# A change to a kernel

A Trainium2 kernel in raw Bass. Each change is traced through the code before it is run; then its result is given, and at the end why.

## The inputs

From the reference program:

~~~python
D_MODEL = 1024
BATCH = 1
SEQ = 512
DEPTH = 2
GLA_HEADS = 4
GLA_DK = 64
GLA_DV = 128
GLA_GATE_RANK = 16
GLA_GATE_TEMP = 16.0
GLA_CHUNK = 64
NSA_HEADS = 8
NSA_KV_GROUPS = 2
NSA_HPG = NSA_HEADS // NSA_KV_GROUPS
NSA_DH = 64
NSA_CMP_BLOCK = 32
NSA_CMP_STRIDE = 16
NSA_CMP_HIDDEN = 128
NSA_SEL_BLOCK = 64
NSA_TOPN = 16
NSA_WINDOW = 512
NSA_QBLOCK = 128
NSA_BRANCHES = 3
SGU_WIDTH = 2 * D_MODEL
SGU_GROUPS = 8
SGU_CHUNK = 128
FFN_HIDDEN = 4 * D_MODEL
NORM_EPS = 1e-6
NEG_BIG = -1e30
POS_BIG = 1e30
EVEN_PROJ_SIZES = (GLA_HEADS * GLA_DK, GLA_HEADS * GLA_DK, GLA_HEADS * GLA_DV, GLA_GATE_RANK, GLA_HEADS * GLA_DV, NSA_HEADS * NSA_DH, NSA_KV_GROUPS * NSA_DH, NSA_KV_GROUPS * NSA_DH, NSA_KV_GROUPS * NSA_DH, NSA_KV_GROUPS * NSA_DH, NSA_KV_GROUPS * NSA_DH, NSA_KV_GROUPS * NSA_DH, NSA_HEADS * NSA_BRANCHES)
EVEN_PROJ_WIDTH = sum(EVEN_PROJ_SIZES)
EVEN_MIX_WIDTH = GLA_HEADS * GLA_DV + NSA_HEADS * NSA_DH
DEPTH_2 = 1
GRID_W = 64
HEAD_DIM = 64
def setup_inputs(seed=0):
    out = dict(first_inputs(seed))
    for name, value in second_inputs(seed + 1).items():
        if name != "x":
            out[name + "_2"] = value
    return out
def setup_inputs(seed=0):
    import zlib
    import numpy as np
    out = dict(_drawn_inputs(seed))
    spreads = {}
    factors = {'nsa_gate_b': 4.689,
     'o_ln_g': 3.8,
     'o_ln_b': 22.564,
     'ln0_b_2': 2.8,
     'b_in_2': 8.0,
     'na_rpb_2': 42.814,
     'swa_sink_2': 64.0,
     'b_out_2': 3.355,
     'ln1_b_2': 2.782,
     'b_ff1_2': 6.871,
     'b_ff2_2': 3.332,
     'ln2_b_2': 2.795}
    for name, (base, spread) in spreads.items():
        noise = np.random.default_rng([zlib.crc32(name.encode()), seed]).standard_normal(out[name].shape)
        drawn = base * np.exp(spread * noise) if base else spread * noise
        out[name] = jnp.asarray(drawn.astype(out[name].dtype))
    for name, factor in factors.items():
        out[name] = (out[name] * factor).astype(out[name].dtype)
    return out
~~~

## The kernel

This version passes the check below. Parts that the changes do not touch are left out, as marked.

~~~python
from contextlib import ExitStack
import numpy as np
import concourse.bass as bass
from concourse import mybir
F32 = mybir.dt.float32
F32R = mybir.dt.float32r
BF16 = mybir.dt.bfloat16
ACT = mybir.ActivationFunctionType
ALU = mybir.AluOpType
AX = mybir.AxisListType
P = 128
T = 512
# ... lines 13 to 32 left out
STAGES = [("mix0_in", 23), ("mix0_gla", 4), ("mix0_nsa", 4), ("ffn0", 64), ("sgu_in", 32), ("sgu_out", 16), ("ffn1", 64),
          ("mix2_in", 18), ("mix2_gate", 16), ("mix2_branch", 8),
          ("mix2_out", 8), ("ffn2", 64)]
# ... lines 36 to 109 left out
LED = ("mix0_in", "ffn0", "ffn1", "mix2_in", "ffn2")
# ... lines 111 to 122 left out
TAIL_AT = {"ffn0": 4, "sgu_out": 6, "ffn1": 7, "mix2_out": 9, "ffn2": 11}
# ... lines 124 to 169 left out
def build(nc, stream, x, vec, con, rope, cmp_pos, cmp_w1, cmp_w2, gate_w, w_s, b_s, rpb, mask, out, stop=None):
    with ExitStack() as ctx:
# ... lines 172 to 299 left out
        def pe_free_bank(pe, bank, n, more=0):
# ... lines 301 to 307 left out
        def pe_panel(pe, n, operand, ready=None, more=0, free_more=0, blocks=range(KC), bank=None, free=True,
                     last=True, start=True, stop=True, split=True, looped=False):
            if free:
                pe_free(pe, n, free_more)
            if split:
# ... lines 313 to 315 left out
            for i, k in enumerate(blocks):
                if ready is not None:
                    pe.wait_ge(ready[0], ready[1] + k + 1)
# ... lines 319 to 359 left out
        STEPS = ([("rs", 0), ("step", 0), ("out", 0), ("step", 1), ("step", 2), ("out", 1), ("step", 3),
                  ("out", 2), ("out", 3), ("step", 4), ("step", 5), ("split", 2), ("step", 6), ("split", 3),
                  ("step", 7), ("last", 0), ("split", 4)],
                 [("rs", 1)] + [("step", k) for k in range(8)] + [("last", 1), ("split", 5), ("split", 6)])
        def tail_base(name):
            return BASE[name] + dict(STAGES)[name] - 4, TAIL_AT[name]
        def pe_tail(pe, name, operand, after, inside=lambda s, q, k: None):
# ... lines 367 to 387 left out
        def pe_quad(pe, name, ready, after):
            n0 = BASE[name]
            for s in range(2):
                for k in range(KC):
# ... lines 392 to 396 left out
                    hi_ready, lo_ready = ready(s, k)
# ... lines 398 to 427 left out
        def quad_out(eng, name, c):
            if c < 3:
                eng.wait_ge(sem("quad_done"), 3 * LED.index(name) + c + 1)
# ... lines 431 to 438 left out
        def dve_tail(dve, name, s, p, dst):
            n0, t0 = tail_base(name)
            if s == 0:
                dve.wait_ge(sem("tail_a"), t0 + p + 1)
            else:
                dve.wait_ge(panel_done, n0 + 2 * p + 2)
            src = ps[p if s else 4 + p][:, :].rearrange("p (c t) -> p c t", c=2)
            two = dst[:, 4 + 2 * p:6 + 2 * p, half(s)]
            ins = nc.vector.tensor_tensor(two, two, src, ALU.add)
            if s == 0:
                ins.then_inc(sem("tail_out"), 1)
            else:
                ins.then_inc(taken["dve"], 2)
# ... lines 452 to 517 left out
                        dve_post_add(dve, r, s, i)
                        if i >= 1:
                            lo(s, i - 1)
                    elif what == "last":
                        lo(s, KC - 1)
                    elif what == "out":
                        out(1, i)
                    else:
                        dve_split(dve, BASE[name] + i - AHEAD)
        def act_boundary(act, r, name, g_pre, square):
            def hi(s, k):
                act.wait_ge(sem("h_ready"), 16 * r + 8 * s + k + 1)
                nc.scalar.activation(xa[:, k, 0, half(s)], h[:, k, half(s)], ACT.Copy, scale=col("norm_g", g_pre * KC + k))\
                    .then_inc(sem("pre_hi"), 1)
            def split(q):
                act_split(act, BASE[name] + q - AHEAD)
            split(0)
            split(1)
            for q in range(4):
                square(0, q)
            act_post_sd(act, r, 0)
            hi(0, 0)
            square(1, 0)
            hi(0, 1)
            hi(0, 2)
            square(1, 1)
            hi(0, 3)
            square(1, 2)
            square(1, 3)
            split(2)
            hi(0, 4)
            hi(0, 5)
            act_post_sd(act, r, 1)
            split(3)
            hi(0, 6)
            hi(0, 7)
            split(4)
            for k in range(KC):
                hi(1, k)
            split(5)
            split(6)
        def pre_ready(name):
            return lambda s, k: tuple((sem(part), PRE_AT[name] + 8 * s + k + 1) for part in ("pre_hi", "pre_lo"))
        def dve_pre_lo(dve, g, k):
            dve.wait_ge(sem("pre_hi"), k + 1)
            nc.vector.scalar_tensor_tensor(out=xa[:, k, 1], in0=h[:, k], scalar=col("norm_g", g * KC + k),
                                           in1=xa[:, k, 0].bitcast(F32), op0=ALU.mult, op1=ALU.subtract)\
                .then_inc(sem("pre_lo"), 1)
        def act_pre(act, g, k):
            nc.scalar.activation(xa[:, k, 0], h[:, k], ACT.Copy, scale=col("norm_g", g * KC + k))\
                .then_inc(sem("pre_hi"), 1)
        def dve_squares(dve, i, beside):
            for k in range(1, KC):
                dve.wait_ge(sem("sq_ready"), 8 * i + k + 1)
                if k > 1:
                    dve.wait_ge(sem("sq_summed"), 8 * i + k)
                nc.vector.tensor_tensor(part[:, :], sq[:, 0] if k == 1 else part[:, :], sq[:, k % 2], ALU.add)\
                    .then_inc(sem("sq_summed"), 2 if k == 1 else 1)
                beside(k)
        def act_items(act, name, dst, src, n=KC, first=0):
            for k in range(n):
                act_item(act, ITEM[name] + k, dst[:, first + k], src(ITEM[name] + k))
        def pool_items(pool, name, dst, src, n=KC, first=0):
            for k in range(n):
                pool_item(pool, ITEM[name] + k, dst[:, first + k], src(ITEM[name] + k))
        def tile(i):
            return xf[:, i % 4]
        def pool_mean_full(pool, m, src, ready):
            for k in range(1, 4):
                pool.wait_ge(*ready(k))
                if k > 1:
                    pool.wait_ge(sem("mean_part"), MEAN_PART[m] + k - 1)
                nc.gpsimd.tensor_tensor(part[:, :], src[:, 0] if k == 1 else part[:, :], src[:, k], ALU.add)\
                    .then_inc(sem("mean_part"), 1)
        def pe_mean(pe, m, s, src, ready):
            if m > 0:
                pe.wait_ge(sem("mean_part"), MEAN_PART[m] + 3)
                nc.tensor.matmul(ps[2 - 2 * s][:, half(s)], mean_w, part[:, half(s)], start=True, stop=False)
            for k in range(0 if m == 0 else 4, KC):
                pe.wait_ge(*ready(k))
                mm = nc.tensor.matmul(ps[2 - 2 * s][:, half(s)], mean_w, src[:, k, half(s)], start=(m == 0 and k == 0),
                                      stop=k == KC - 1)
            mm.then_inc(sem("mean_summed"), 1)
        def dve_centre(dve, m, s, k, src):
            if k == 0:
                dve.wait_ge(sem("mean_summed"), 2 * m + s + 1)
            nc.vector.tensor_tensor(h[:, k, half(s)], src[:, k, half(s)], ps[2 - 2 * s][:, half(s)], ALU.subtract)\
                .then_inc(sem("centred"), 1)
        def pool_base_sum(pool):
            pool.wait_ge(sem("h_ready"), 48)
            for k in range(1, KC):
                if k > 1:
                    pool.wait_ge(sem("base_sum"), k - 1)
                nc.gpsimd.tensor_tensor(spare[:, :], h[:, 0] if k == 1 else spare[:, :], h[:, k], ALU.add)\
                    .then_inc(sem("base_sum"), 1)
        def pe_base_mean(pe):
            pe.wait_ge(sem("base_sum"), KC - 1)
            nc.tensor.matmul(ps[5][:, :], mean_w, spare[:, :], start=True, stop=True).then_inc(sem("base_mean"), 1)
        def dve_base_centre(dve, k):
            dve.wait_ge(sem("base_mean"), 1)
            dve.wait_ge(sem("sq_ready"), 8 * 2 + KC)
            nc.vector.tensor_tensor(h[:, k], h[:, k], ps[5][:, :], ALU.subtract).then_inc(sem("base_centred"), 1)
        def acc_final(s, k):
            n0, t0 = tail_base("ffn1")
            if k < 4:
                return taken["dve"], READS["dve"][n0 - 4 + k + 1]
            if s == 0:
                return sem("tail_out"), t0 + k // 2 - 1
            return taken["dve"], READS["dve"][n0 + 2 * (k // 2) - 2]
        def pe_gain_mean(pe, s, blocks):
            if blocks[0] == 4:
                pe.wait_ge(sem("gain"), 1)
                pe.wait_ge(*acc_final(s, 4))
                pe.wait_ge(sem("gain_part"), 7)
                nc.tensor.matmul(ps[2 - 2 * s][:, half(s)], mean_w, spare[:, half(s)], start=True, stop=False)
            for k in blocks:
                pe.wait_ge(*acc_final(s, k))
                mm = nc.tensor.matmul(ps[2 - 2 * s][:, half(s)], stat[:, GAIN, k:k + 1].to_broadcast([P, P]),
                                      acc[:, k, half(s)], start=False, stop=k == KC - 1)
                if k == KC - 1:
                    mm.then_inc(sem("mean_summed"), 1)
        def pool_gain_part(pool, k):
            pool.wait_ge(*acc_final(0, k))
            gain = col("norm_g", 7 * KC + k).to_broadcast([P, T])
            if k == 0:
                pool.wait_ge(sem("base_mean"), 1)
                nc.gpsimd.tensor_tensor(spare[:, :], acc[:, 0], gain, ALU.mult).then_inc(sem("gain_part"), 1)
                return
            pool.wait_ge(sem("gain_part"), 2 * k - 1)
            nc.gpsimd.tensor_tensor(gained[:, :], acc[:, k], gain, ALU.mult).then_inc(sem("gain_part"), 1)
            pool.wait_ge(sem("gain_part"), 2 * k)
            nc.gpsimd.tensor_tensor(spare[:, :], spare[:, :], gained[:, :], ALU.add).then_inc(sem("gain_part"), 1)
        def act_scale_sd(act, s):
            act.wait_ge(sem("post_summed"), 2 * 3 + s + 1)
            nc.scalar.activation(rs[:, half(s)], ps[6 + s][:, half(s)], ACT.Sqrt).then_inc(sem("post_sd"), 1)
            act.wait_ge(sem("post_sd"), 2 * 3 + s + 1)
            nc.scalar.activation(lneps[:, half(s)], rs[:, half(s)], ACT.Square, scale=ROOT8_LN).then_inc(sem("eps_sq"), 1)
        def dve_gain(dve, s, k):
            if k == 0:
                dve.wait_ge(sem("mean_summed"), s + 1)
            dve.wait_ge(sem("post_sq"), 8 * 3 + (k + 1 if k < 4 else 4 + 2 * s + k // 2 - 1))
            nc.vector.scalar_tensor_tensor(out=acc[:, k, half(s)], in0=acc[:, k, half(s)], scalar=col("norm_g", 7 * KC + k),
                                           in1=ps[2 - 2 * s][:, half(s)], op0=ALU.mult, op1=ALU.subtract)\
                .then_inc(sem("gained"), 1)
        def dve_base_scale(dve, s, k):
            if k == 0:
                dve.wait_ge(sem("post_sd"), 2 * 3 + s + 1)
                dve.wait_ge(sem("base_centred"), KC)
            nc.vector.tensor_tensor(h[:, k, half(s)], h[:, k, half(s)], rs[:, half(s)], ALU.mult)\
                .then_inc(sem("base_scaled"), 1)
        def dve_join(dve, s, k):
            dve.wait_ge(sem("base_scaled"), 8 * s + k + 1)
            dve.wait_ge(sem("gained"), 8 * s + k + 1)
            nc.vector.tensor_tensor(h[:, k, half(s)], h[:, k, half(s)], acc[:, k, half(s)], ALU.add)\
# ... lines 672 to 710 left out
        FFNS = ("ffn0", "ffn1", "ffn2")
        def pe_ffn(pe, s, ready, after, squares=None, tail=None, inside=lambda s, q, k: None):
            base = BASE[s]
            u0 = 4 * KC * FFNS.index(s)
            pe_quad(pe, s, ready, after)
# ... lines 716 to 737 left out
        def act_ffn(act, s, bias=None, r=None, squares=None):
            base = BASE[s]
            u0 = 4 * KC * FFNS.index(s)
# ... lines 741 to 753 left out
            for j in range(2 * KC):
# ... lines 755 to 757 left out
                if s == "ffn2" and j < KC:
# ... lines 759 to 782 left out
        def dve_ffn(dve, s):
            base = BASE[s]
            u0 = 4 * KC * FFNS.index(s)
# ... lines 786 to 792 left out
            def gather(g, j):
# ... lines 794 to 796 left out
                if g is first and s != "ffn2":
# ... lines 798 to 1119 left out
        def _(pool):
# ... lines 1121 to 1222 left out
            pool_ln(2, "ffn2", acc, False)
        @block.tensor
        def _(pe):
# ... lines 1226 to 1429 left out
            def beside_nsa(i):
# ... lines 1431 to 1456 left out
                if i in OUT_AT:
                    cmp_output(OUT_AT.index(i))
# ... lines 1459 to 1594 left out
                        pe.wait_ge(lo_done, n + 1)
                    for k in range(KC):
                        for w, xx in ((0, 0), (0, 1), (1, 0)):
                            mm = nc.tensor.matmul(ps[0 if s else 4][:, half(c)].rearrange("p (t d) -> p t d", t=2),
                                                  ring[:, SLOT[n], w, k * P:(k + 1) * P], y_block(KC * i + k, xx, 2 * s, 2),
                                                  start=(i == 0 and k == 0 and w == 0 and xx == 0),
                                                  stop=(i == 1 and k == KC - 1 and w == 1))
                    if s == 1:
                        mm.then_inc(panel_done, 1)
                        if q == 0:
                            pe_post(pe, 2, 0)
                    elif q == 3:
                        mm.then_inc(sem("tail_a"), 1)
            def tail3(s, q):
                if (s, q) == (0, 3):
                    pe_gain_mean(pe, 0, (4, 5))
                if (s, q) == (1, 0):
                    pe_post(pe, 3, 0)
            def inside3(s, q, k):
                if (s, q, k) == (1, 0, 3):
                    pe_gain_mean(pe, 0, (6, 7))
            pe_ffn(pe, "ffn1", pre_ready("ffn1"), sums(2)[1], 2, tail3, inside3)
            pe_var(pe, 0, 0, lnsq)
            pe_gain_mean(pe, 1, range(4, KC))
            pe_post(pe, 3, 1)
            def quad0(s, k):
                if s == 0 and k in (5, 6):
                    pe_var(pe, 0, 1, lnsq, range(4 * k - 20, 4 * k - 16))
            pe_quad(pe, "mix2_in", ln_ready(0), quad0)
            for i in range(5, 12):
                n = M2 + i
                pe_panel(pe, n, xa)
                if n - 1 in VT:
                    pe_value(pe, n - 1)
            pe_blocks(pe, M2 + 12, range(0, 2), xa)
            pe_value(pe, M2 + 11)
            G2 = BASE["mix2_gate"]
            def beside_na(i):
                if i == 1:
                    pe.wait_ge(sem("v_done"), 10)
                if i < NA_UNITS:
                    pe_blocks(pe, M2 + 12, [b for b in blocks_beside(i, 6, NA_UNITS) if b >= 2], xa)
                elif i < NA_UNITS + SWA_UNITS:
                    pe_blocks(pe, G2, blocks_beside(i - NA_UNITS, 12, SWA_UNITS), xa)
                for c in range(6):
                    if NA_END[c] + 1 != i:
                        continue
                    if c == 5:
                        pe.wait_ge(sem("rope_out"), 5)
                        pe_value(pe, M2 + 17)
                        continue
                    pe.wait_ge(taken["act"], READS["act"][M2 + 13 + c])
                    if c >= 1:
                        pe.wait_ge(sem("rope_out"), c)
                    nc.tensor.matmul(ps[3][:, :], cons[:, CON["rot"]:CON["rot"] + P], rtmp[:, c % 2],
                                     start=True, stop=True).then_inc(sem("rope_turn"), 1)
                if i == NA_UNITS - 1:
                    pe.wait_ge(sem("rope_out"), 5)
                if i == NA_UNITS + 1:
                    pe.wait_ge(sem("v_done"), 15)
            pe_attention(pe, U_NA, NU, (a_p, a_pt), beside_na)
            for j in range(12, 16):
                pe_panel(pe, G2 + j, xa)
            for c in range(KC):
                n = BASE["mix2_branch"] + c
                pe_panel(pe, n, xb, (sem("o_lo"), 0) if c == 0 else None, blocks=range(4), last=False)
                if c >= 2:
                    pe.wait_ge(sem("branch_taken"), c - 1)
                pe_panel(pe, n, xb, (sem("o_lo"), 0) if c == 0 else None, blocks=range(4, 8), free=False,
                         bank=ps[6 + c % 2])
            for k in range(4):
                pe_panel(pe, BASE["mix2_out"] + k, xs, item_ready("mixed") if k == 0 else None)
            def pe_ln(m, name, src):
                n0, t0 = tail_base(name)
# ... lines 1669 to 1675 stand in the diff
                        pe_mean(pe, m, 1, src, lambda i: (taken["dve"], READS["dve"][n0 + 2 * (i // 2) - 2]))
                    if s == 0 and k == 5:
                        pe_var(pe, m, 1, xfh)
                return tail, quad
            tail, quad = pe_ln(1, "mix2_out", h)
            pe_tail(pe, "mix2_out", xs, tail)
            pe_ffn(pe, "ffn2", ln_ready(1), quad, None, pe_ln(2, "ffn2", acc)[0])
            pe_mean(pe, 2, 1, acc, lambda k: (taken["dve"], READS["dve"][BASE["ffn2"] + 60 + 2 * (k // 2) - 2]))
            pe_var(pe, 2, 1, xfh)
        @block.scalar
        def _(act):
            chain = Chain(act, "act_chain")
            act.wait_ge(sem("warm"), 1)
            nc.scalar.activation(rs[:, 0:2], spare[:, 0:2], ACT.Copy)
            act.wait_ge(sem("first_in"), 16)
            nc.scalar.activation(ring[:, 0, 0, 0:T], raw[:, 0, 1, 0:T], ACT.Copy).then_inc(sem("first_hi"), 1)
            act.wait_ge(sem("vecs_in"), 16)
            for k in range(KC):
                if k in (2, 4, 6):
                    act_split(act, k // 2 - AHEAD)
                act.wait_ge(sem(f"x_in{k}"), 16)
                act_pre(act, 0, k)
                if k == 0:
                    act.wait_ge(landed[0], 16)
                    nc.scalar.activation(ring[:, 0, 0, T:2 * T], raw[:, 0, 1, T:2 * T], ACT.Copy).then_inc(hi_done, 1)
            for k in range(KC):
                act_square(act, 0, k, h[:, k])
            act_split(act, M0 + 1)
            nc.scalar.activation(rs[:, 0:2], spare[:, 0:2], ACT.Sqrt)
            act.wait_ge(sem("cons_in"), 16)
            act.wait_ge(sem("x_summed"), 1)
            nc.scalar.activation(stat[:, 15, 0:TB], ps[2][:, 0:TB], ACT.Sqrt, bias=con_col("eps6"))
            nc.scalar.activation(ps[7][:, :], ps[7][:, :], ACT.Sqrt, bias=con_col("eps6")).then_inc(sem("pre_sd"), 1)
            def copy_out(n, dst, func=ACT.Copy, **kw):
                act.wait_ge(panel_done, n + 1)
                return nc.scalar.activation(dst, ps[BANK[n]][:, :], func, **kw).then_inc(taken["act"], 1)
            def gla_gates(p):
                act.wait_ge(sem("gla_gate"), p + 1)
                chain(nc.scalar.activation(g_b[:, p], ps[4 + p][:, :], ACT.Identity, bias=col("gla_b", p)))
                chain(nc.scalar.activation(g_t[:, p], g_b[:, p], ACT.Abs))
            def gla_logs():
                for p in range(2):
                    chain(nc.scalar.activation(g_t[:, p], g_t[:, p], ACT.Exp, scale=-1.0))
                for p in range(2):
                    nc.scalar.activation(g_t[:, p], g_t[:, p], ACT.Ln, bias=con_col("one")).then_inc(sem("gla_ln"), 1)
            def gla_exps(p):
                act.wait_ge(sem("gla_cum"), p + 1)
                nc.scalar.activation(xf[:, 2 + p], g_b[:, p], ACT.Exp)
                nc.scalar.activation(xf[:, p], g_b[:, p], ACT.Exp, scale=-1.0)
                act.wait_ge(sem("gla_diff"), p + 1)
                nc.scalar.activation(g_t[:, p], g_t[:, p], ACT.Exp).then_inc(sem("gla_exp"), 1)
            def gla_keys_out(p):
                act.wait_ge(sem("gla_zero"), 1)
                act.wait_ge(sem("gla_kturn"), p + 1)
                for odd in range(2):
                    r = slice(HD * odd, HD * odd + HD)
                    nc.scalar.activation(g_ke[r, p, :, odd], ps[4 + p][r, :].rearrange("p (t d) -> p t d", t=TB),
                                         ACT.Copy).then_inc(sem("gla_ke"), 1)
            def gla_scores_out(hd):
                act.wait_ge(sem("gla_scores"), hd + 1)
                for odd in range(2):
                    r = slice(HD * odd, HD * odd + HD)
                    src = ps[4 + hd][r, :].rearrange("p (t d) -> p t d", t=TB)[:, :, HD * odd:HD * odd + HD]
                    nc.scalar.activation(g_at[r, hd, :, HD * odd:HD * odd + HD], src, ACT.Copy)\
                        .then_inc(sem("gla_scores_out"), 1)
            def gla_out(t):
                for odd in range(2):
                    bank = ps[(6 if t % 2 else 4) + odd]
                    act.wait_ge(sem("gla_out"), 2 * t + odd + 1)
                    dst = g_o[:, t].rearrange("p (q o d) -> p q o d", q=2, o=2)[:, :, odd]
                    nc.scalar.activation(dst, bank[:, 0:256].rearrange("p (q d) -> p q d", q=2), ACT.Copy)\
                        .then_inc(sem("gla_out_taken"), 1)
            for i in range(21):
                n = M0 + i
# ... lines 1750 to 1930 left out
            def split_to(name, q):
                act_split(act, BASE[name] + q - AHEAD)
            split_to("mix2_in", 0)
            split_to("mix2_in", 1)
# ... lines 1935 to 1940 left out
            split_to("mix2_in", 2)
            act_post_square(act, 3, "ffn1", 1, 1)
            split_to("mix2_in", 3)
            act_var_sd(act, 0, 0)
            for k in range(KC):
                act_ln_out(act, 0, 0, k, "ln0_b")
                if k == 1:
                    act_scale_sd(act, 1)
            for k in range(KC):
                act_var_square(act, 0, 1, k, lnsq)
            split_to("mix2_in", 4)
            act_var_sd(act, 0, 1)
            for k in range(KC):
                act_ln_out(act, 0, 1, k, "ln0_b")
            for q in (5, 6):
                split_to("mix2_in", q)
            for i in range(12):
                n = M2 + i
                if i >= 4:
                    act_split(act, n)
                b = col("b_in", i)
                if i < 4:
                    quad_out(act, "mix2_in", i)
                    nc.scalar.activation(by_piece(a_q[:, i]), by_row(ps[BANK[n]][:, :]), ACT.Identity,
                                         bias=bqa[:, i:i + 1], scale=HD ** -0.5).then_inc(taken["act"], 1)
                elif i < 8:
                    act.wait_ge(panel_done, n + 1)
                    for q in range(2):
                        dst = a_k[:, i - 4].rearrange("p (q e r c) -> p q r e c", q=2, e=4, r=NA_ROWS)[:, q]
                        keys = ps[BANK[n]][:, :].rearrange("p (r e q c) -> p q r e c", r=NA_ROWS, e=4, q=2)[:, q]
                        ins = nc.scalar.activation(dst, keys, ACT.Identity, bias=b)
                    ins.then_inc(taken["act"], 1)
                else:
                    act_value(act, n, b)
            def beside(i, first, count, take):
                units = NA_UNITS if count == 6 else SWA_UNITS
                if 0 <= i < units:
                    for b in blocks_beside(i, count, units):
                        if b % KC == 0 and take is None:
                            act_split(act, first + b // KC)
                        if b % KC == KC - 1 and take is not None:
                            take(b // KC)
            def split_na(i):
                beside(i, M2 + 12, 6, None)
                beside(i - NA_UNITS, BASE["mix2_gate"], 12, None)
            def take_swa(c):
                b = col("b_in", 12 + c)
                if c == 5:
                    act_value(act, M2 + 17, b)
                    return
                if c >= 2:
                    act.wait_ge(sem("rope_out"), c - 1)
                copy_out(M2 + 12 + c, rtmp[:, c % 2], ACT.Identity, bias=b)
            def take_gate(j):
                copy_out(BASE["mix2_gate"] + j, sig[:, j], ACT.Identity, bias=col("b_in", 18 + KC * (j % 2) + j // 2))
            def sigmoid(j):
                act.wait_ge(taken["act"], READS["act"][BASE["mix2_gate"] + j + 1])
                nc.scalar.activation(sig[:, j], sig[:, j], ACT.Sigmoid).then_inc(sem("sig_ready"), 1)
            def beside_na(i):
                beside(i, M2 + 12, 6, take_swa)
                beside(i - NA_UNITS, BASE["mix2_gate"], 12, take_gate)
            act_table(ACT.Exp)
            act_attention(act, U_NA, NU, (a_p, a_pt), split_na, beside_na, out_heads)
            act_table(ACT.Sigmoid)
            for j in range(12, 16):
                act_split(act, BASE["mix2_gate"] + j)
                take_gate(j)
                sigmoid(j - 12)
            for c in range(KC):
                act_split(act, BASE["mix2_branch"] + c)
                for j in range(2 * c + 4, min(2 * c + 6, 2 * KC)):
                    sigmoid(j)
                act_item(act, ITEM["mixed"] + c, xs[:, c], tile(ITEM["mixed"] + c))
            act_table(ACT.Sqrt)
            for k in range(5):
                act_split(act, BASE["mix2_out"] + k)
            split_to("ffn2", 0)
# ... lines 2018 to 2028 stand in the diff
            act_var_sd(act, 1, 1)
            for k in range(KC):
                act_ln_out(act, 1, 1, k, "ln1_b")
            for q in (5, 6):
                split_to("ffn2", q)
            act_ffn(act, "ffn2", "b_ff1")
            for s in range(2):
                for k in range(KC):
                    act_var_square(act, 2, s, k, xfh)
                act_var_sd(act, 2, s)
                for k in range(KC):
                    act.wait_ge(sem("normed"), 16 * 2 + 8 * s + k + 1)
                    nc.scalar.activation(h[:, k, half(s)], h[:, k, half(s)], ACT.Identity, bias=col("ln2_b", k))\
                        .then_inc(sem("y_ready"), 1)
        @block.vector
        def _(dve):
            chain = Chain(dve, "dve_chain")
            nc.vector.memset(spare[:, :], 1.0).then_inc(sem("warm"), 1)
            dve.wait_ge(sem("first_hi"), 1)
            nc.vector.tensor_tensor(ring[:, 0, 1, 0:T], raw[:, 0, 1, 0:T], ring[:, 0, 0, 0:T].bitcast(F32),
                                    ALU.subtract).then_inc(sem("first_lo"), 1)
            dve.wait_ge(sem("vecs_in"), 16)
            for k in range(KC):
                dve_pre_lo(dve, 0, k)
                if k == 0:
                    dve.wait_ge(hi_done, 1)
                    nc.vector.tensor_tensor(ring[:, 0, 1, T:2 * T], raw[:, 0, 1, T:2 * T], ring[:, 0, 0, T:2 * T].bitcast(F32),
                                            ALU.subtract).then_inc(lo_done, 1)
                if k in (1, 3, 5):
                    dve_split(dve, k // 2 + 1 - AHEAD)
            dve_squares(dve, 0, lambda k: None)
            dve_split(dve, M0 + 1)
            nc.vector.tensor_scalar(stat[:, 8, 4:12], vecs[:, VEC["sink"]:VEC["sink"] + 8], -1.0, None, ALU.mult)
            chain(nc.vector.tensor_scalar(bqa[:, :], vecs[:, VEC["b_in"]:VEC["b_in"] + 4], HD ** -0.5, None,
                                          ALU.mult))
            dve.wait_ge(sem("cons_in"), 16)
            dve.wait_ge(sem("pre_sd"), 1)
            nc.vector.reciprocal(stat[:, 15, TB:2 * TB], stat[:, 15, 0:TB])
            chain(nc.vector.reciprocal(rs[:, :], ps[7][:, :]))
            def gla_decay(p):
                dve.wait_ge(sem("gla_ln"), p + 1)
                chain(nc.vector.scalar_tensor_tensor(out=g_b[:, p], in0=g_b[:, p], scalar=0.0, in1=g_t[:, p],
                                                     op0=ALU.min, op1=ALU.subtract))
                chain(nc.vector.tensor_scalar(g_t[:, p], g_b[:, p], 1.0 / 16.0, None, ALU.mult))
                nc.vector.tensor_tensor_scan(g_b[:, p], cons[:, CON["scan"]:CON["scan"] + T], g_t[:, p], 0.0,
                                             ALU.mult, ALU.add).then_inc(sem("gla_cum"), 1)
                dve.wait_ge(sem("gla_cum"), p + 1)
                bc = g_b[:, p].rearrange("p (c i) -> p c i", i=GLA_CHUNK)
                nc.vector.tensor_tensor(g_t[:, p].rearrange("p (c i) -> p c i", i=GLA_CHUNK),
                                        bc[:, :, GLA_CHUNK - 1:GLA_CHUNK].to_broadcast([P, 2 * TB, GLA_CHUNK]), bc,
                                        ALU.subtract).then_inc(sem("gla_diff"), 1)
            def gla_scale(p):
                dve.wait_ge(sem("gla_exp"), p + 1)
                dve.wait_ge(taken["dve"], 5)
                nc.vector.tensor_tensor(g_t[:, p], g_t[:, p], g_k[:, p], ALU.mult).then_inc(sem("gla_kend"), 1)
                nc.vector.tensor_copy(stat[:, 2 + p, 0:8], xf[:, 2 + p, GLA_CHUNK - 1::GLA_CHUNK])
                dve.wait_ge(sem("gla_kend"), p + 1)
                nc.vector.tensor_tensor(g_q[:, p], g_q[:, p], xf[:, 2 + p], ALU.mult)
                nc.vector.tensor_tensor(g_k[:, p], g_k[:, p], xf[:, p], ALU.mult).then_inc(sem("gla_kt"), 1)
            def gla_step(c):
                dve.wait_ge(sem("gla_ds"), c + 1)
                if c == 0:
                    nc.vector.memset(g_s[:, 0], 0.0)
                    dve.wait_ge(sem("gla_kt"), 2)
                else:
                    dve.wait_ge(sem("gla_state"), c)
                for p in range(2):
                    for odd in range(2):
                        r = slice(HD * odd, HD * odd + HD)
                        src = ps[4 + c % 2][r, (2 * p + odd) * P:(2 * p + odd + 1) * P]
                        if c == 0:
                            ins = nc.vector.tensor_copy(g_s[r, 1, p], src)
                        else:
# ... lines 2102 to 2274 left out
            def beside_nsa(i):
# ... lines 2276 to 2289 left out
                if i in OUT_AT:
                    cmp_add(OUT_AT.index(i))
# ... lines 2292 to 2335 left out
            def out_tail(name):
                return lambda s, q: dve_tail(dve, name, s, q // 2, acc) if q % 2 else None
# ... lines 2338 to 2432 left out
            def split_to(name, q):
                dve_split(dve, BASE[name] + q - AHEAD)
# ... lines 2435 to 2440 left out
            split_to("mix2_in", 0)
            split_to("mix2_in", 1)
            for p in range(2):
                dve_tail(dve, "ffn1", 0, p, acc)
# ... lines 2445 to 2447 left out
            dve_tail(dve, "ffn1", 1, 0, acc)
            dve_tail(dve, "ffn1", 1, 1, acc)
            split_to("mix2_in", 2)
            split_to("mix2_in", 3)
# ... lines 2452 to 2458 left out
            split_to("mix2_in", 4)
# ... lines 2460 to 2462 left out
            for q in (5, 6):
                split_to("mix2_in", q)
            def rope_out(c):
                dve.wait_ge(sem("rope_turn"), c + 1)
                s = HD ** -0.5 if c < 4 else 1.0
                nc.vector.scalar_tensor_tensor(out=rtmp2[0][:, :], in0=rtmp[:, c % 2], scalar=s, in1=ropes[:, 0],
                                               op0=ALU.mult, op1=ALU.mult)
                chain(nc.vector.scalar_tensor_tensor(out=rtmp2[1][:, :], in0=ps[3][:, :], scalar=s,
                                                     in1=ropes[:, 1], op0=ALU.mult, op1=ALU.mult))
                dst = w_q[:, c] if c < 4 else w_k[:, 0]
                nc.vector.tensor_tensor(dst, rtmp2[0][:, :], rtmp2[1][:, :], ALU.add).then_inc(sem("rope_out"), 1)
                dve.wait_ge(sem("rope_out"), c + 1)
            for i in range(4, 12):
                n = M2 + i
                dve_split(dve, n)
                if n - 1 in VT:
                    dve_value(dve, n - 1, a_v[:, :, (i - 9) * P:(i - 8) * P])
            dve_value(dve, M2 + 11, a_v[:, :, 3 * P:4 * P])
            def beside(i, first, count):
                units = NA_UNITS if count == 6 else SWA_UNITS
                if 0 <= i < units:
                    for b in blocks_beside(i, count, units):
                        if b % KC == 0:
                            dve_split(dve, first + b // KC)
            def beside_na(i):
                beside(i, M2 + 12, 6)
                beside(i - NA_UNITS, BASE["mix2_gate"], 12)
                for c in range(6):
                    if NA_END[c] + 1 != i:
                        continue
                    if c == 0:
                        dve.wait_ge(sem("pool_in2"), 32)
                    if c < 5:
                        rope_out(c)
                    else:
                        dve_value(dve, M2 + 17, w_v[:, :, :])
            def mix_values(i):
                if i in (0, 1):
                    dve.wait_ge(sem("v_done"), 10)
                    nc.vector.tensor_copy(a_vm[0:64, i], a_v[0:64, 2 + i]).then_inc(sem("v_done"), 1)
                    nc.vector.tensor_copy(a_vm[64:P, i], a_v[64:P, i]).then_inc(sem("v_done"), 1)
            dve_attention(dve, chain, U_NA, NU, (a_p, a_pt), mix_values, beside_na, out_heads)
            for j in range(12, 16):
                dve_split(dve, BASE["mix2_gate"] + j)
            for k in range(KC):
                nc.vector.tensor_scalar(h[:, k], h[:, k], ALPHA, col("b_out", k), ALU.mult, ALU.add)\
                    .then_inc(sem("h_scaled"), 1)
            for c in range(KC):
                n = BASE["mix2_branch"] + c
                i = ITEM["mixed"] + c
                dve_split(dve, n)
                dve.wait_ge(panel_done, n + 1)
                dve.wait_ge(sem("sig_ready"), 2 * c + 2)
                xf_free(dve, i)
                nc.vector.tensor_tensor(sig[:, 2 * c], sig[:, 2 * c], ps[BANK[n]][:, :], ALU.mult)\
                    .then_inc(taken["dve"], 1)
                chain(nc.vector.tensor_tensor(sig[:, 2 * c + 1], sig[:, 2 * c + 1], ps[6 + c % 2][:, :], ALU.mult))
                nc.vector.tensor_tensor(xf[:, i % 4], sig[:, 2 * c], sig[:, 2 * c + 1], ALU.add)\
                    .then_inc(sem("xf_ready"), 1)
                dve.sem_inc(sem("branch_taken"), 1)
            dve.wait_ge(sem("h_scaled"), KC)
            B = BASE["mix2_out"]
            for k in range(4):
                dve_split(dve, B + k)
                dve.wait_ge(panel_done, B + k + 1)
                nc.vector.tensor_tensor(h[:, k], h[:, k], ps[BANK[B + k]][:, :], ALU.add).then_inc(taken["dve"], 1)
            dve_split(dve, B + 4)
            def dve_ln(m, name, src, g, following=None):
                def split(q):
                    if following is not None:
                        split_to(following, q)
                split(0)
                split(1)
                for p in range(2):
# ... lines 2537 to 2553 stand in the diff
                    dve_norm(dve, m, 1, k, g)
                if following is not None:
                    for q in (5, 6):
                        split(q)
            dve_ln(1, "mix2_out", h, "ln1_g", "ffn2")
            dve_ffn(dve, "ffn2")
            dve_ln(2, "ffn2", acc, "ln2_g")
def packed(inputs):
    f = {k: np.asarray(v) for k, v in inputs.items()}
    def panels(w, cols=None):
        w = w if cols is None else w[:, cols]
        n = w.shape[1] // P
        return w.reshape(KC, P, n, P).transpose(2, 1, 0, 3).reshape(n, P, KC * P)
    def halves(w):
        return w.reshape(4, P, 4, 2, P).transpose(2, 1, 3, 0, 4).reshape(4, P, KC * P)
    def paired(first):
        hd = np.arange(8 * HD).reshape(2, 4, HD).transpose(1, 0, 2).reshape(-1)
        return first + hd
    def quad(w):
        return w.reshape(4, 2, P, T).transpose(0, 2, 1, 3).reshape(4, P, KC * P)
    def led(w, cols=None):
        w = w if cols is None else w[:, cols]
        return np.concatenate([quad(w[:, :T]), panels(w[:, T:])])
    def first(w):
        v = 5 * P
        return np.concatenate([quad(w[:, :T]), panels(w[:, T:v]), quad(w[:, v:v + T]), panels(w[:, v + T:])])
    def ffn(w1, w2):
        parts = []
        for g in range(FF // D):
            parts += [(panels if g else led)(w1[:, g * D:(g + 1) * D]), panels(w2[g * D:(g + 1) * D])]
        return parts
    r = np.arange
    w = f["e_w_in"][0]
    misc = np.concatenate([1024 + r(32), 2832 + r(24), 2728 + r(72)])
    even = np.concatenate([misc, r(0, 1024), r(1040, 1552), paired(1552), r(2320, 2832), r(2064, 2320)])
    w2 = f["w_in_2"][0]
    two = np.concatenate([r(0, 1536), paired(1536), r(2048, 2304)])
    gates = np.concatenate([np.concatenate([2304 + c * P + r(P), 3328 + c * P + r(P)]) for c in range(KC)])
    gp = panels(w2, gates)
    branch = panels(np.concatenate([f["w_branch_na_2"][0], f["w_branch_swa_2"][0][paired(0)]], 0))
    ow = f["o_w_out"][0]
    stream = np.concatenate(
        [first(w[:, even]), halves(f["e_w_out"][0][:512]), halves(f["e_w_out"][0][512:][paired(0)]), *ffn(f["ffn_w1"][0], f["ffn_w2"][0]), *[quad(f["o_w_in"][0][:, c:c + T]) for c in range(2 * D, 4 * D, T)],
         panels(f["o_w_in"][0][:, :2 * D]), np.stack([panels(ow[:D]), panels(ow[D:])], 1).reshape(16, P, KC * P), *ffn(f["ffn_w1"][1], f["ffn_w2"][1]), led(w2, two), gp, branch,
         panels(f["w_out_2"][0]), *ffn(f["w_ff1_2"][0], f["w_ff2_2"][0])])
    def cols(v):
        return v.reshape(-1, P).T
    gate_b = np.zeros((P, 1), np.float32)
    gate_b[32:56, 0] = f["nsa_gate_b"][0]
    b_in = f["b_in_2"][0]
    parts = [f["norm_g"], f["gla_b_gate"], f["gla_norm"], None, f["ln0_g_2"], f["ln0_b_2"], f["ln1_g_2"],
             f["ln1_b_2"], f["ln2_g_2"], f["ln2_b_2"], np.concatenate([b_in[two], b_in[2304:]]), f["b_out_2"],
             f["b_ff1_2"], f["b_ff2_2"], f["o_ln_g"], f["o_ln_b"]]
    vec = np.concatenate([gate_b if p is None else cols(p) for p in parts]
                         + [np.repeat(f["swa_sink_2"], P, 0)], 1)
    q, k = np.mgrid[0:P, 0:P]
    rot = np.zeros((P, P), np.float32)
    for hd in range(0, P, HD):
        for i in range(ROPE_HALF):
            rot[hd + ROPE_HALF + i, hd + i] = -1.0
            rot[hd + i, hd + ROPE_HALF + i] = 1.0
    scan = (r(T) % GLA_CHUNK != 0).astype(np.float32)[None].repeat(P, 0)
    tok = r(T).reshape(TB, P).T[:, :, None]
    seen = (CMP_STRIDE * r(32) + CMP_BLOCK - 1)[None, None] <= tok
    seen[:, :, N_CMP:] = False
    at_row, at_col = r(P) % 64 // PIECE, r(P) // 64 * PIECE + r(P) % PIECE
    key_col = (np.array([0, PIECE, 2 * PIECE, -PIECE])[:, None] + r(PIECE)[None])[None]
    near = np.empty((P, 3, 4, PIECE), bool)
    for t, table in NA_TABLES:
        start = (np.clip(16 * t + at_col - NA_KW // 2, 0, NA_W - NA_KW) - 16 * t)[:, None, None]
        near[:, table] = (key_col >= start) & (key_col < start + NA_KW)
    one = np.ones((P, 1), np.float32)
    con = np.concatenate([np.eye(P), np.full((P, P), 1.0 / D), rot, scan,
# ... lines 2627 to 2668 left out
~~~

## The check

Each version is built for the chip and then run in the instruction-level simulator with its race detector on. The run must end, and the outputs must be finite and agree with the reference within bounds. A version can fail by a data race, a semaphore race, a deadlock, NaN or inf, wrong values, a read of memory that it has not written, or a refusal by the build. The simulator fills memory that was never written with NaN and refuses most reads of bytes that still belong to an earlier tile. The race detector takes semaphore waits and drains, with what follows from them, as order. Queue order serves between TensorE's matmuls and transposes, except in the row-tile case below; on another engine it does not order a compute instruction's write after an earlier compute instruction's read, whatever the distance. It also counts as data races, when nothing orders them, two engines on one PSUM bank and 32-partition quadrant, reads included; two matmuls from different row tiles of one tiling mode into one bank and quadrant; and two Pool instructions in which different Q7 cores both read or both write the same 16 partitions, the cores being counted from each operand's start partition. A wait on an engine's compute instruction covers its earlier compute instructions. Most reads of SBUF or PSUM bytes last written under another tensor's name are refused, padding included.

## Change 1, to the kernel above

~~~diff
--- before.py
+++ after.py
@@ -1669,7 +1669,7 @@
                 def tail(s, q):
                     if s == 1 and q == 0:
                         pe_mean(pe, m, 0, src, lambda k: (sem("tail_out"), t0 + k // 2 - 1))
-                    if (s, q) == (1, m):
+                    if s == 1 and q == 1:
                         pe_var(pe, m, 0, xfh)
                 def quad(s, k):
                     if s == 0 and k == 1:
@@ -2018,11 +2018,11 @@
             split_to("ffn2", 1)
             for k in range(KC):
                 act_var_square(act, 1, 0, k, xfh)
+            split_to("ffn2", 2)
             act_var_sd(act, 1, 0)
             for k in range(KC):
                 act_ln_out(act, 1, 0, k, "ln1_b")
-                if k in (4, 7):
-                    split_to("ffn2", 2 + (4, 7).index(k))
+            split_to("ffn2", 3)
             for k in range(KC):
                 act_var_square(act, 1, 1, k, xfh)
             split_to("ffn2", 4)
@@ -2537,17 +2537,15 @@
                     dve_tail(dve, name, 0, p, src)
                 for k in range(KC):
                     dve_centre(dve, m, 0, k, src)
-                    if k == 5:
-                        dve_tail(dve, name, 1, 0, src)
+                dve_tail(dve, name, 1, 0, src)
+                split(2)
                 dve_var_rs(dve, chain, m, 0)
                 for k in range(KC):
                     dve_norm(dve, m, 0, k, g)
-                    if k == (3 if m == 1 else 1):
-                        dve_tail(dve, name, 1, 1, src)
-                split(2)
+                dve_tail(dve, name, 1, 1, src)
+                split(3)
                 for k in range(KC):
                     dve_centre(dve, m, 1, k, src)
-                split(3)
                 split(4)
                 dve_var_rs(dve, chain, m, 1)
                 for k in range(KC):
~~~

### Trace

1. The hunks in order.
 - PE `tail` in `pe_ln`: `(s, q) == (1, m)` becomes `s == 1 and q == 1`. For m=1 nothing moves; for m=2 `pe_var(pe, 2, 0, xfh)` goes from q=2 to q=1.
 - ACT, mix2_out to ffn2: split 2 moves from inside the `act_ln_out` loop to before `act_var_sd(act, 1, 0)`, and split 3 from k=7 inside the loop to just after it. These touch ring slots and `hi_done`.
 - DVE `dve_ln`: `dve_tail(…,1,0)` goes from after centre k=5 to after k=7; split 2 moves before `dve_var_rs`; `dve_tail(…,1,1)` goes from norm k=3 (m=1) or k=1 (m=2) to after k=7; split 3 goes before the second centres. These touch `ps[0]`, `ps[1]`, `taken["dve"]` and `lo_done`.

2. Split numbering. The opening calls `act_split(act, k // 2 - AHEAD)` for k=2,4,6 handle panels 1,2,3, and `M0 + 1` comes next, so AHEAD is 3 if M0 is 0. Then `mix2_out` arguments 0..4 cover panels 3..7, and split q is relative panel 8+q. The tail panels are 4..7, and their last use is pass s=1. The ring depth is left out. Splits 0 and 1 precede the s=0 tails on DVE, while `pe_mean(pe, m, 0…)` at (1,0) needs `tail_out`. With four slots, split 1 would need panel 5, used after that mean, so the old code would stop. The depth is thus at least 5.

3. Does ACT split 2, now before `act_var_sd`, form a cycle? With depth 5 it needs panel 5, released at (1,1); with depth 6, panel 4 at (1,0). PE reaches (1,1) once mean 0 is issued, which needs the s=0 tails and `mean_part`. `pe_var` needs the eight squares, which ACT issues before split 2. If the hook follows the panel, as `pe_post` follows `panel_done` in the neighbouring tail, panel 5 is finished first. No cycle.

4. DVE, first half, m=1: splits 0,1, tails (0,0),(0,1), centres 0..7, then tail (1,0) waiting `panel_done >= n0 + 2`. That needs q=0,1 of pass 1; mean 0 is one earlier stop of PE. Even with PE already parked in `pe_var`, the squares need centres 0..7, all now before the tail. Split 2 on DVE needs ACT's hi part, which follows squares fed by those centres. It closes.

5. Does tail (1,1), waiting `n0 + 4`, starve anyone? It now follows norms 0..7. The norms need `dve_var_rs`, hence `pe_var` and ACT's root, neither needing tail (1,1). PE runs q=2,3 after `pe_var`. ffn2's quad at (0,0) needs the first-half outputs; at (0,1) it calls `pe_mean(pe, m, 1…)`, waiting for `READS["dve"][n0 + 2 * (i // 2) - 2]`. Tail (1,1) follows the norms directly, so that count arrives. Should quad wait for `ps[1]` too, the norms still do not wait for quad as printed.

6. Split 3: ACT places it after all eight `act_ln_out`, each fed by norms already ahead of DVE's tail (1,1). It needs panel 6 at most (depth 5), done at (1,2). DVE's split 3 then precedes centre(1,0). ACT's squares of half 1 come after its own split 3, so neither engine awaits the other's later work. PE's `pe_var(…,1)` at quad (0,5) uses ffn2 panels 0..2, split already. Split 4 needs (1,3) at most.

7. Banks and data. Second mean writes `ps[0]`; tail (1,0) reads it and increments `taken["dve"]` first, and mean waits on that. Centres of half 0 read `ps[2]`; tails touch only `half(1)` of `src`, the norms half 0. Centre (1,k) reads tail (1,1)'s output, ordered through `mean_summed`. The two tails keep their order, so `taken["dve"]` counts are the same; splits also stay 0..6 on both engines, so `hi_done` and `lo_done` keep their meaning. The `ps[1]` read is later: whether quad reuses that bank is in omitted lines, but quad could start after norm 0 before too, ahead of the old k=3 tail, so order already had to come from a wait or other banks.

8. m=2: `split` is empty. PE's variance at (1,1) needs ACT squares of centres 0..7, which follow the s=0 tails; tail (1,0) of DVE needs only (1,1). ACT has finished `act_ffn` by then without needing q=2. The variance bank is in omitted helpers; m=1 uses the same position, and mean 0 already required first-four reads through `mean_part` and the s=0 reads through `tail_out`. ACT's half-1 squares follow its first root, so the xfh reads are done.

9. No fault was reached. The riskiest new access is the late `ps[1]` read; its count stays in the second mean's wait on `taken["dve"]`. The forecast is a pass, with residual risk in the omitted slot and quad lines.

Verdict before the run: it passes the check (chance of passing: 90 in 100).

### Result

The version failed with a data race.

~~~text
PsumBankConflict: PSUM bank conflict (core 0): PE WRITE(ps0) and the earlier DVE READ(ps0) both use PSUM bank 0, partitions 0-31, and nothing orders them: the earlier instruction is DVE instruction #1695 and engine PE is only synchronized with DVE instructions through #1694.
Prior Instruction I-18013 : DVE TensorTensor out=[dt.float32@acc_68_set+2304:[[4096, 128], [512, 2], [1, 256]]] in=[dt.float32@acc_68_set+2304:[[4096, 128], [512, 2], [1, 256]], dt.float32@ps0_set:[[512, 128], [1, 512]]] op=AluOpType.add  update:S[dve_taken]+=2
Current Instruction I-12200 :  PE Matmult wait:S[mean_part]>=6 out=[dt.float32@ps0_set+256:[[512, 128], [1, 256]]] in=[dt.float32@part_58_set+256:[[512, 128], [1, 256]], dt.float32@cons_60_set+128:[[1156, 128], [1, 128]]] start_tensor_calc=True stop_tensor_calc=False tile_size=(128, 128) tile_position=(0, 0) 
~~~

## Trying a fix

The DVE read of `ps0` adds into `acc` at offset 2304 (blocks 4 and 5, half 1): it is `dve_tail(dve, name, 1, 0, src)` for ffn2, number 1695. The PE write is the first matmul of `pe_mean(pe, 2, 1, acc, ...)`. It waits only for `mean_part` at 6; step 7's wait on `taken["dve"]`, from `ready(4)`, comes after it, inside the loop. Before the change the tail followed centre 5, so the squares of centres 6 and 7, which `pe_var(pe, m, 0, xfh)` needs, covered it. Moving the tail behind centre 7 ended that cover: PE likely knows DVE only through centre 7, number 1694. The repair must order the first matmul after the tail's read. Waiting for `ready(4)` before it does so and leaves every moved line in place; `pe_gain_mean` already waits for `acc_final(s, 4)` there.

~~~diff
--- before.py
+++ after.py
@@ -592,4 +592,5 @@
         def pe_mean(pe, m, s, src, ready):
             if m > 0:
+                pe.wait_ge(*ready(4))
                 pe.wait_ge(sem("mean_part"), MEAN_PART[m] + 3)
                 nc.tensor.matmul(ps[2 - 2 * s][:, half(s)], mean_w, part[:, half(s)], start=True, stop=False)
~~~

For half 1, `ready(4)` is the `taken["dve"]` count after tail (1,0), so its read of `ps0` is ordered before the first mean matmul. PE waits for that count two lines later anyway, and nothing waits on the first matmul alone, so no cycle can be added. The tail of blocks 6 and 7 keeps its wait at k=6. What remains is a second fault hidden behind the first, in the left-out bank or variance lines; that risk looks small. Chance of passing: 88 in 100.

The patched version passed the check.

The run confirms that waiting for `ready(4)` before the opening matmul ends the race; the patched version was not run on a chip. The patch cures the fault and keeps every moved line. It also makes the opening matmul of both first-half means, m=1 and m=2, wait for `tail_out`, which this fault did not need, so that matmul can no longer run before the tail. The second-half mean of m=1 gets the earlier wait on `taken["dve"]` as well, though the message reports only m=2. No hunk was run alone.

## Why change 1 failed

For m > 0 `pe_mean` opens with a matmul that stands behind the `mean_part` wait alone. `pe.wait_ge(*ready(k))`, on which step 7 relied, begins only in the loop after it. Until the change, the tail stood after centre k=5, and `pe_var(pe, 2, 0, xfh)` needs ACT's squares of all eight centres. A wait on a DVE instruction covers the earlier ones, so this chain, made for the variance, also ordered the read of `ps[0]`. With the tail behind centre 7, no wait on a first-half centre reaches it, and the second-half centres come only after this mean.

The deciding rule, in the check's text and the Trainium skill's PSUM page, is that two engines on one bank and quadrant must be ordered. That page says the hardware does not arbitrate, and a collision gives an error and wrong data. A chip has the same hole, though PE's intervening variance and panel work makes an actual overlap improbable; this was not run.

The trace in hindsight. Step 7 went wrong: "tail (1,0) reads it and increments `taken["dve"]` first, and mean waits on that". It assumed that the wait precedes every matmul of the mean. Step 5 names the `READS` wait for m=1 only to show that its count arrives, which says nothing of the opening matmul.

For m=1 a different order plausibly serves: quad's k=0 wait on first-half outputs implies DVE norms, which follow tail (1,0). `ln_ready` is left out, so this is likely only.

Step 8 examined m=2 but never visited the second mean after `pe_ffn`, where no following panels wait on norms. Listing PE's waits before that mean, and comparing the tail's old place with its new one, would have shown the lost order. Step 9 rested on the same wait without checking which matmuls it precedes, and named `ps[1]` as the risk instead of `ps[0]`. The patched version supplies the wait that step 7 took for granted.

To carry over. When a PSUM read moves later past instructions that another engine waits on, find the first matmul that rewrites the bank and check which waits stand before that matmul, for each call of the shared helper, not merely somewhere in it.
